# A change to a kernel

A Trainium2 kernel in raw Bass. Each change is traced through the code before it is run; then its result is given, and at the end why.

## The inputs

From the reference program:

~~~python
D_MODEL = 1024
BATCH = 1
SEQ = 256
DEPTH = 2
CHUNK = 64
LOOKBACK_CHUNKS = 8
BAND = (LOOKBACK_CHUNKS + 1) * CHUNK
N_MIXERS = 2
N_HEADS = 16
HEAD_DIM = D_MODEL // N_HEADS
MAX_REL = 128
N_REL = 2 * MAX_REL + 1
SSM_GROUP = 16
SSM_GROUPS = D_MODEL // SSM_GROUP
SSM_STATE = 64
DT_MIN = 1e-3
DT_MAX = 1e-1
N_EXPERT_GROUPS = 4
EXPERTS_PER_GROUP = 8
N_EXPERTS = N_EXPERT_GROUPS * EXPERTS_PER_GROUP
TOP_K = 2
D_EXPERT = D_MODEL // 4
RMS_EPS = 1e-6
NEG_BIG = -1e30
kernel_name = "interleaved_chunkattn_s5_hiermoe"
_drawn_inputs = setup_inputs
def setup_inputs(seed: int = 0) -> dict:
    key = jax.random.key(seed)
    ks = jax.random.split(key, 24)
    n_attn = (DEPTH + 1) // 2
    n_ssm = DEPTH // 2
    D, F = D_MODEL, D_EXPERT
    nrm = jax.random.normal
    f32 = jnp.float32
    log_step = jax.random.uniform(ks[5], (n_ssm, SSM_GROUPS), f32,
                                  float(np.log(DT_MIN)), float(np.log(DT_MAX)))
    lam_im_base = jnp.pi * jnp.arange(SSM_STATE, dtype=f32)
    return {
        "x": nrm(ks[0], (BATCH, SEQ, D), f32),
        "norm_mix": 1.0 + 0.02 * nrm(ks[1], (DEPTH, D), f32),
        "norm_ffn": 1.0 + 0.02 * nrm(ks[2], (DEPTH, D), f32),
        "norm_final": 1.0 + 0.02 * nrm(ks[3], (D,), f32),
        "attn_w_qkv": nrm(ks[4], (n_attn, D, 3 * D), f32) * D ** -0.5,
        "attn_w_o": nrm(ks[6], (n_attn, D, D), f32) * D ** -0.5,
        "attn_rel_bias": 0.1 * nrm(ks[7], (n_attn, N_HEADS, N_REL), f32),
        "ssm_lambda_re": -0.5 + 0.01 * nrm(ks[8], (n_ssm, SSM_GROUPS, SSM_STATE), f32),
        "ssm_lambda_im": lam_im_base + 0.01 * nrm(ks[9], (n_ssm, SSM_GROUPS, SSM_STATE), f32),
        "ssm_log_step": log_step,
        "ssm_b_re": nrm(ks[10], (n_ssm, SSM_GROUPS, SSM_STATE, SSM_GROUP), f32) * (2 * SSM_GROUP) ** -0.5,
        "ssm_b_im": nrm(ks[11], (n_ssm, SSM_GROUPS, SSM_STATE, SSM_GROUP), f32) * (2 * SSM_GROUP) ** -0.5,
        "ssm_c_re": nrm(ks[12], (n_ssm, SSM_GROUPS, SSM_GROUP, SSM_STATE), f32) * SSM_STATE ** -0.5,
        "ssm_c_im": nrm(ks[13], (n_ssm, SSM_GROUPS, SSM_GROUP, SSM_STATE), f32) * SSM_STATE ** -0.5,
        "ssm_d": nrm(ks[14], (n_ssm, D), f32),
        "ssm_w_out": nrm(ks[15], (n_ssm, D, 2 * D), f32) * D ** -0.5,
        "moe_w_group_router": nrm(ks[16], (DEPTH, D, N_EXPERT_GROUPS), f32) * D ** -0.5,
        "moe_b_group_router": 0.01 * nrm(ks[17], (DEPTH, N_EXPERT_GROUPS), f32),
        "moe_w_expert_router": nrm(ks[18], (DEPTH, N_EXPERT_GROUPS, D, EXPERTS_PER_GROUP), f32) * D ** -0.5,
        "moe_b_expert_router": 0.01 * nrm(ks[19], (DEPTH, N_EXPERT_GROUPS, EXPERTS_PER_GROUP), f32),
        "moe_w_gate": nrm(ks[20], (DEPTH, N_EXPERTS, D, F), f32) * D ** -0.5,
        "moe_w_up": nrm(ks[21], (DEPTH, N_EXPERTS, D, F), f32) * D ** -0.5,
        "moe_w_down": nrm(ks[22], (DEPTH, N_EXPERTS, F, D), f32) * F ** -0.5,
    }
def setup_inputs(seed=0):
    import zlib
    import numpy as np
    out = dict(_drawn_inputs(seed))
    spreads = {}
    factors = {}
    for name, (base, spread) in spreads.items():
        noise = np.random.default_rng([zlib.crc32(name.encode()), seed]).standard_normal(out[name].shape)
        drawn = base * np.exp(spread * noise) if base else spread * noise
        out[name] = __import__('jax').numpy.asarray(drawn.astype(out[name].dtype))
    for name, factor in factors.items():
        out[name] = (out[name] * factor).astype(out[name].dtype)
    return out
~~~

## The kernel

This version passes the check below. Parts that the changes do not touch are left out, as marked.

~~~python
from contextlib import ExitStack
import numpy as np
# ... lines 3 to 8 stand in the diff
AX = mybir.AxisListType
P = 128
D = 1024
T = 256
TT = T // P
KT = D // P
H, HD = 16, 64
# ... lines 16 to 19 left out
G, GC, NS = 64, 16, 64
ST = G * NS // P
Q = 8
NK = T // Q
BLK = 4
GJ = G // BLK
JP = GJ // 2
LAGS = Q + 1
EG, EPG = 4, 8
E = EG * EPG
F = D // 4
FT = F // P
CAP = 32
WINDOWS = T // CAP
ROUND = P // CAP
OCT = 2 * ROUND
QS = OCT * CAP
NO = E // OCT
# ... lines 38 to 43 left out
RING = 4
SLOT = 3 * D * F // P
REV = 2 * T - 1 - P
WCOL = D // RING
HPS = WCOL // P
UNITS = 6
MAT = D * F // P
GU = 2 * MAT
GUB, HTB, DNB = 4, 7, 5
LEAD = (Q - 1) * GC
NT = Q
SPREAD = (6, 4, 2, 0)
TOE_COPIES = 6
REGROUP = (4, 5, 7, 0)
# ... lines 58 to 64 stand in the diff
        base = (nc.sbuf_base + 63) // 64 * 64
        where = [base]
        def fixed(name, shape, dt=F32):
# ... lines 68 to 71 left out
        def sem(name):
            return ctx.enter_context(nc.semaphore(name))
# ... lines 74 to 81 left out
        q4_at = where[0]
        q4 = fixed("q4", [P, 4 * T])
        par = fixed("par", [P, 5, ST])
# ... lines 85 to 88 left out
        ident = ident_pad[:, LEAD:]
        before = fixed("before", [P, P])
# ... lines 91 to 109 left out
        gslot_o = fixed("gslot_o", [P, 1])
# ... lines 111 to 113 left out
        def at(name, shape, off, dt=F32):
            return nc.alloc_sbuf_tensor_at(name, shape, dt, offset=arena + 4 * off)
# ... lines 116 to 122 left out
        rb_row = at("rb_row", [H, NREL], 13632)
        rb_rev = at("rb_rev", [H, REV], 13952)
# ... lines 125 to 139 stand in the diff
        hid = at("hid", [P, 2, F], 7680)
        hidT = at("hidT", [P, 2, FT, P], 8192)
        gq = at("gq", [P, TT, OCT], 8704)
        gslot = at("gslot", [P, 2], 8720)
        disc = at("disc", [ST, 12, P], 17952)
# ... lines 145 to 149 left out
        wC = at("wC", [P, LAGS, 2, ST, GC], 8736)
        bbar = at("bbar", [P, 2, ST, GC], 17952)
        apw = at("apw", [P, 2, LAGS, ST], 18976)
        c_raw = at("c_raw", [P, 2, KT, 2, NS], 8736)
        b_raw = at("b_raw", [P, 2, ST, GC], 5120)
        lags = bbar[:].rearrange("p a s c -> p (a s c)")
# ... lines 156 to 185 left out
        ps = ctx.enter_context(nc.psum_tensor("ps", [P, 8, 512], F32))
# ... lines 187 to 201 left out
        tr_done, tr_evac = sem("tr_done"), sem("tr_evac")
# ... lines 203 to 208 stand in the diff
        tab_ready, tab_turned, tab_evac = (sem(n) for n in ("tab_ready", "tab_turned", "tab_evac"))
# ... lines 210 to 219 left out
        count_ready = sem("count_ready")
# ... lines 221 to 223 left out
        class MoeSems:
            def __init__(self, tag):
# ... lines 226 to 237 left out
                self.down_done = sem(f"down_done_{tag}")
                self.yh_done = sem(f"yh_done_{tag}")
                self.yl_done = sem(f"yl_done_{tag}")
                self.comb_done = sem(f"comb_done_{tag}")
# ... lines 242 to 245 left out
        spill = MoeSems("spill")
# ... lines 247 to 252 left out
        class Pass:
            def __init__(self, S, n, rounds=2, tiles=ROUND, layer=None, octet=None, buf=0):
# ... lines 255 to 261 left out
                self.pickT = pickT_o if self.spill else pickT[buf]
                self.gslot = gslot_o if self.spill else gslot
                self.gslots = 1 if self.spill else ROUND
# ... lines 265 to 270 stand in the diff
            octs = [Pass(main, NO * layer + j, layer=layer, octet=j, buf=j % 2) for j in range(NO)]
            return octs[:2] + [Pass(spill, layer, rounds=1, tiles=1, layer=layer)] + octs[2:]
# ... lines 273 to 291 left out
            return 16 * loads + (64 + 32 * layer if full is slot_full else 16 * (s == 0))
# ... lines 293 to 298 stand in the diff
        out_rows = out[0].rearrange("(k r u) d -> u r k d", r=BLK, u=TT)
# ... lines 300 to 308 left out
        def _(sp):
# ... lines 310 to 313 left out
            def load_qkv(s):
                for i in range(3):
                    sp.dma_start(ring[:, s, :].rearrange("p (i k n) -> p i k n", i=3, k=KT)[:, i],
                                 wqkv[:, :, i * D + s * WCOL:i * D + (s + 1) * WCOL]).then_inc(slot_full[s], 16)
            def load_first():
                dst = ring[:, 0, :].rearrange("p (i k n) -> p i k n", i=3, k=KT)
                sp.dma_start(dst[:, 0], wqkv[:, :, 0:WCOL]).then_inc(second_full[0], 16)
                sp.dma_start(dst[:, 1], wqkv[:, :, D:D + WCOL]).then_inc(down_full[0], 16)
                for ks in (slice(0, 3), slice(3, 6), slice(6, KT)):
                    sp.dma_start(dst[:, 2, ks], wqkv[:, ks, 2 * D:2 * D + WCOL]).then_inc(slot_full[0], 16)
# ... lines 324 to 362 left out
            def gate_up(layer, e, s, half, full, rows=slice(0, MAT)):
                src = (wg, wu)[half][:, bass.ds(E * layer + e, 1), rows].rearrange("p o n -> p (o n)")
                sp.dma_start(ring[:, s, half * MAT + rows.start:half * MAT + rows.stop], src).then_inc(full, 16)
            def down(layer, e, s, full):
                src = wd[:, bass.ds(E * layer + e, 1), :].rearrange("p o n -> p (o n)")
# ... lines 368 to 556 left out
        def _(pool):
# ... lines 558 to 563 left out
            def weigh_rows(layer):
                dst, last = (xn, xw)[layer], 2 * RING * (layer + 1)
# ... lines 566 to 577 left out
            def discretise():
# ... lines 579 to 607 left out
                G_.tensor_scalar(d[:, 7, :], t1, -1.0, float(np.pi / 2), ALU.mult, ALU.add).then_inc(disc_ready, 1)
# ... lines 609 to 616 left out
                G_.tensor_tensor(den, t1, t2, ALU.add).then_inc(disc_ready, 1)
# ... lines 618 to 623 left out
                pc(G_.tensor_tensor(t1, aim, lr, ALU.mult))
                pc(G_.tensor_tensor(t2, nre, li, ALU.mult))
# ... lines 626 to 632 stand in the diff
                fim = par[:, 1, :].unsqueeze(2).to_broadcast([P, ST, GC])
                t = tmp[:].rearrange("p (r s c) -> p r s c", r=2, c=GC)
                for r, (fa, fb, op) in enumerate(((fre, fim, ALU.subtract), (fim, fre, ALU.add))):
# ... lines 636 to 638 left out
                pool.sem_inc(disc_ready, 1)
            def powers():
# ... lines 641 to 645 left out
                while m < Q:
# ... lines 647 to 652 left out
                    pc(G_.tensor_tensor(cr, cr, t, ALU.subtract))
                    pc(G_.tensor_tensor(ci, ar, bi, ALU.mult))
                    pc(G_.tensor_tensor(t, ai, br, ALU.mult))
# ... lines 656 to 662 stand in the diff
                    if i == 1:
                        pool.wait_ge(main.down_done, 2)
                    if i == 2:
                        pool.wait_ge(main.down_done, 3)
                    lags = slice(2 * i + 1, 2 * i + 3)
# ... lines 668 to 795 left out
        def _(act):
# ... lines 797 to 850 left out
            def evac_o(hp):
                act.wait_ge(o_done, hp + 1)
                rows = ps[:, 7, 0:T].rearrange("p (t q) -> p t q", t=TT)[:, :, ::-1].rearrange("p t (k r u) -> p u r t k", r=BLK, u=TT)
# ... lines 854 to 856 left out
            for s in range(1, RING + 1):
# ... lines 858 to 867 left out
                if s == 2:
                    act.wait_ge(small_loaded, 16 * 19)
                    act.wait_ge(rev_stored, 16)
                    nc.scalar.activation(disc[:, 0, 0:2], logstep[:], ACT.Exp).then_inc(disc_curves, 1)
                if s == 3:
                    act.wait_ge(disc_ready, 1)
                    nc.scalar.activation(disc[:, 2, :], disc[:, 1, :], ACT.Exp).then_inc(disc_curves, 1)
            act.wait_ge(disc_ready, 2)
            nc.scalar.activation(disc[:, 8:10, :], disc[:, 6:8, :], ACT.Sin).then_inc(disc_curves, 1)
            def take_gathered(p, us):
                for u in us:
                    if u < p.units:
                        act.wait_ge(p.S.gath_done, p.units * p.n + u + 1)
                        if p.spill:
                            nc.scalar.copy(xg_o[:], ps[:, DNB, 0:KT * CAP].rearrange("p (c s) -> p c s", c=KT))\
                              .then_inc(p.S.xg_evac, 1)
# ... lines 884 to 889 stand in the diff
                    act.wait_ge(p.S.gath_done, 4 * p.n + u + 1)
                    nc.scalar.copy(xg[:, 4 * half:4 * half + 4, P * r:P * (r + 1)],
                                   ps[:, DNB + u % 2, :].rearrange("p (c s) -> p c s", c=4)).then_inc(p.S.xg_evac, 1)
                act.wait_ge(p.S.turn_done, p.n + 1)
                nc.scalar.copy(p.pickT[:], ps[:, 0, :].rearrange("p (r t) -> p r t", r=p.rounds)).then_inc(p.S.pt_evac, 1)
# ... lines 895 to 903 left out
            def moe_act(p, after):
                S = p.S
                slots = CAP if p.spill else P
                for r in range(p.rounds):
# ... lines 908 to 932 left out
                    if r == 0 and p.layer == 0 and p.table and p.table < 3:
                        if p.table == 2:
                            act.wait_ge(wb_stored, 16 * 1)
# ... lines 936 to 951 stand in the diff
            def moe_start(p):
                take_gathered(p, range(4))
                take_turned(p)
            def layer_moe(layer):
                nc.scalar.activation(unread[:], ones[:, 0:1], ACT.Sqrt)
                for g in range(4):
                    tt, half = divmod(g, 2)
# ... lines 959 to 963 left out
                for tt in range(TT):
                    act.wait_ge(rows_ready, 3 * layer + tt + 1)
                    nc.scalar.activation(xn[:, tt, :], (xn, xw)[layer][:, tt, :], ACT.Copy, scale=small[:, 6, tt:tt + 1]).then_inc(xn_ready, 1)
                act.wait_ge(exps_ready, 2 * layer + 1)
# ... lines 968 to 973 stand in the diff
                most = act.value_load(count_i[0:1, layer:layer + 1], min_val=0, max_val=T)
# ... lines 975 to 990 left out
            def take_outputs(h):
                dst = yT[:].rearrange("p (b f) (u r k) -> p f r u b k", f=2, u=TT, r=BLK)[:, h]
                for b in range(2):
                    act.wait_ge(yT_turned, 2 * h + b + 1)
                    src = ps[:, BANK[4 + 2 * h + b], :].rearrange("p (r u b k) -> p r u b k", r=2, u=TT, b=BLK)
# ... lines 996 to 999 left out
            def copy_down(l):
                down = GC * (Q - 1 - l)
                step = P if l == 7 else 64 if l == 3 else 32
                for r0 in range(0, P - down, step):
                    nc.scalar.copy(toe(l, slice(r0 + down, r0 + down + step)), lags[r0:r0 + step]).then_inc(u_evac_a, 1)
# ... lines 1005 to 1039 left out
        def _(dve):
# ... lines 1041 to 1252 left out
            def overflow(layer):
# ... lines 1254 to 1272 left out
                V.tensor_copy(count_i[:, layer:layer + 1], top).then_inc(count_ready, 1)
# ... lines 1274 to 1280 left out
                dve.wait_ge(count_ready, layer + 1)
            def take_gslot(p):
                dve.wait_ge(p.S.turn_done, p.n + 1)
                if p.spill:
                    V.tensor_copy(gslot_o[:], ps[:, HTB, 256:257]).then_inc(p.S.gslot_ready, 1)
                    return
                for h in range(ROUND):
                    part = slice(CAP * h, CAP * (h + 1))
                    V.tensor_copy(gslot[part, :], ps[part, HTB, 256 + h:256 + h + OCT + ROUND + 1:OCT + ROUND]).then_inc(p.S.gslot_ready, 1)
            def add_combined(p, units):
                order = (0, 2, 1, 3) if p.closes(p.rounds - 1) else range(4)
                for u in units:
                    tt, h = divmod(u, 2)
                    dve.wait_ge(p.S.comb_done, 4 * p.n + order.index(u) + 1)
# ... lines 1295 to 1298 left out
                    V.tensor_tensor(xs, xs, add, ALU.add).then_inc(p.S.x_added, 1)
# ... lines 1300 to 1305 stand in the diff
                    make_pick(next_pick, group_of(next_pick.octet))
                for r in range(p.rounds):
# ... lines 1308 to 1316 left out
                    if r == 0 and p.layer == 0:
                        if p.table and p.table < 3:
# ... lines 1319 to 1349 stand in the diff
                    return
                add_combined(p, (1, 3) if p.closes(p.rounds - 1) else range(4))
                dve.wait_ge(S.x_added, S.x0 + 4 * p.n + 4)
            def place_factors():
                dve.wait_ge(main.gath_done, 4 * NO)
                lk(V.memset(place_l[:], 0.0))
                lk(V.tensor_reduce(chunk_of[:].unsqueeze(2), ident.rearrange("p (r k) -> p k r", r=BLK), AX.X, ALU.add))
                lk(V.tensor_reduce(block_of[:].unsqueeze(2), ident.rearrange("p (r k) -> p r k", r=BLK), AX.X, ALU.add))
                for tt in range(TT):
# ... lines 1359 to 1377 stand in the diff
                for par_g, bank in enumerate(banks):
                    ins = V.tensor_tensor(bbar[:, par_g, JP * i:JP * (i + 1), :],
                                          ps[:, bank, 0:JP * GC].rearrange("p (j c) -> p j c", c=GC), dsk[:, :, par_g, :], ALU.add)
# ... lines 1381 to 1390 left out
            def layer_moe(layer):
# ... lines 1392 to 1401 left out
                with dve.If(most > CAP):
                    W = more[layer]
                    if layer:
                        dve.wait_ge(rows_ready, 6)
                        dve.wait_ge(main.comb_done, 4 * 2 * NO)
                        for tt in range(TT):
                            V.tensor_copy(x[:, tt, 512:D], ps[:, 2 * tt + 1, :]).then_inc(main.x_added, 1)
# ... lines 1409 to 1423 left out
                    if layer:
                        for tt in range(TT):
                            V.tensor_tensor(xh[:, tt, :], x[:, tt, 0:512], normw[:, 0:512], ALU.mult).then_inc(W.window, 1)
                            V.tensor_copy(ps[:, 2 * tt + 1, :], x[:, tt, 512:D]).then_inc(W.x_added, 1)
# ... lines 1428 to 1431 left out
            def chunk_norm():
# ... lines 1433 to 1446 left out
                V.tensor_scalar(ms, ss, 1.0 / D, EPS, ALU.mult, ALU.add).then_inc(ms_ready, 1)
# ... lines 1448 to 1453 left out
                lk(V.tensor_scalar(t0, t1, -0.5, 1.5, ALU.mult, ALU.add))
# ... lines 1455 to 1461 stand in the diff
                    V.tensor_tensor(uT[:, 4 * b:4 * (b + 1)].rearrange("p j (b k) -> p (j b) k", k=NK),
# ... lines 1463 to 1518 left out
        def _(pe):
            mm = nc.tensor.matmul
            def turn_first():
                for g in range(4):
                    tt, half = divmod(g, 2)
# ... lines 1524 to 1532 left out
            def turn_rows(layer):
                for g in range(4):
                    tt, half = divmod(g, 2)
# ... lines 1536 to 1565 left out
            def scores(hp):
# ... lines 1567 to 1569 left out
                for h in range(2):
                    rows = slice(HD * h, HD * (h + 1))
# ... lines 1572 to 1585 left out
            def mix(hp):
# ... lines 1587 to 1590 left out
                for h in range(2):
                    rows = slice(HD * h, HD * (h + 1))
                    vv = v[:, (hp // HPS) % 2]
                    cols = slice(HD * (2 * (hp % HPS) + h), HD * (2 * (hp % HPS) + h + 1))
# ... lines 1595 to 1647 left out
            def router(layer):
                pe.wait_ge(disc_ready, 1)
                for tt in range(TT):
                    pe.wait_ge(tr_evac, 4 * (layer + 1) + 2 * (tt + 1))
                    for kt in range(KT):
                        ins = mm(ps[:, 5, tt * NR:(tt + 1) * NR], xnT[:, kt, tt * P:(tt + 1) * P], router_w[:, layer, kt, :],
# ... lines 1654 to 1659 stand in the diff
                mm(ps[:, 3, E:2 * E], ones[:], sel[:, 0, :], start=False, stop=True).then_inc(rank_done, 1)
                mm(ps[:, HTB, 0:E], ones[:], sel[:, 0, :], start=True, stop=False)
                mm(ps[:, HTB, 0:E], ones[:], sel[:, 1, :], start=False, stop=True).then_inc(rank_done, 1)
                keep_warm(6, WARM["ranks"])
                pe.wait_ge(xn_ready, 4 * layer + 4)
            def gather(p, us, halves=False):
                for u in us:
# ... lines 1667 to 1670 left out
                    if p.spill:
                        cs, n, cols = range(KT), CAP, pick_o
                    else:
                        cs, n, cols = range(2 * u, 2 * u + 2), QS, pick
                    if halves:
                        cs, n, part = range(4 * (u % 2), 4 * (u % 2) + 4), P, slice(ROUND * (u // 2), ROUND * (u // 2 + 1))
# ... lines 1677 to 1690 left out
            def turn_pick(p, bank=GUB):
                rows = slice(0, p.rows)
# ... lines 1693 to 1704 left out
            def moe_start(p):
# ... lines 1706 to 1723 stand in the diff
                        ins = nc.tensor.transpose(ps[:, bank + st // 2, (2 * (st % 2) + r) * P:(2 * (st % 2) + r + 1) * P],
                                                  wbt[:, st, r].rearrange("p m c -> p (m c)"), ident)
                ins.then_inc(tab_turned, 1)
            def lag_products(i, banks):
                pe.wait_ge(tab_ready, i + 1)
                for st in range(JP):
                    for r in range(2):
                        for par_g, bank in enumerate(banks):
                            rows = slice(NS * par_g, NS * (par_g + 1))
# ... lines 1733 to 1735 left out
            def regroup(blocks, done=None):
                for r in range(BLK):
                    here = slice(NK * r, NK * (r + 1))
                    for b in blocks:
                        for tt in range(TT):
                            half = 256 * (TT - 1 - tt)
# ... lines 1742 to 1745 left out
            def spread(some):
                for i in some:
# ... lines 1748 to 1750 left out
                    mm(ps[:, BANK[4 + i % 4], :], ident_pad[:, GC * l:GC * l + P],
                       lags[:, 512 * (i % 2):512 * (i % 2 + 1)], start=True, stop=True).then_inc(toe_done, 1)
# ... lines 1753 to 1764 left out
            def moe_pe(p, before_p, after, passed=None):
                S, rows = p.S, slice(0, p.rows)
# ... lines 1767 to 1832 left out
                def turn_hidden(r):
                    pe.wait_ge(S.hid_ready, p.k + r + 1)
                    for j in range(FT):
                        if p.spill:
                            for h in range(ROUND):
                                part = slice(CAP * h, CAP * (h + 1))
# ... lines 1839 to 1843 left out
                def down_product(r):
                    pe.wait_ge(S.hT_evac, p.k + r + 1)
                    loaded(r, down_full)
                    for j in range(FT if p.spill else 0):
                        for h in range(ROUND):
                            w = ring[:, 0, GU:SLOT].rearrange("p (j d) -> p j d", j=FT)[:, j, 256 * h:256 * (h + 1)]
                            ins = mm(ps[CAP * h:CAP * (h + 1), DNB, 0:256], hidT[:, r, j, 0:CAP], w,
                                     start=(j == 0), stop=(j == FT - 1), tile_position=(0, CAP * h))
                    thirds = p.layer and p.closes(r)
# ... lines 1853 to 1859 stand in the diff
                            for b in cols:
                                for h in range(p.tiles):
# ... lines 1862 to 1869 left out
                                    ins = mm(ps[CAP * h:CAP * (h + 1), DNB + b, :], hidT[:, r, j, CAP * h:CAP * (h + 1)], w,
# ... lines 1871 to 1881 stand in the diff
                    if passed:
                        pe.wait_ge(S.down_done, p.k + r + 1)
                        pe.sem_inc(passed, 1)
                def down_quarter(r, col, bank):
                    for j in range(FT):
                        for h in range(ROUND):
                            w = ring[:, h, GU:SLOT].rearrange("p (j d) -> p j d", j=FT)[:, j, col:col + 256]
                            ins = mm(ps[CAP * h:CAP * (h + 1), bank, 0:256], hidT[:, r, j, CAP * h:CAP * (h + 1)], w,
                                     start=(j == 0), stop=(j == FT - 1), tile_position=(0, CAP * h))
# ... lines 1891 to 1897 stand in the diff
                def combine(r, units=range(4)):
                    if p.spill:
                        for tt in range(TT):
# ... lines 1901 to 1916 stand in the diff
                else:
                    pe.wait_ge(S.xg_evac, p.units * (p.n + 1))
                    pe.wait_ge(S.pt_evac, p.n + 1)
                for r in range(p.rounds):
                    final = r == p.rounds - 1
                    if p.layer and p.closes(r):
                        pe.wait_ge(before_p.S.x_added, 4 * before_p.n + 4)
                        for tt in range(TT):
                            mm(ps[:, 2 * tt + 1, :], ident, x[:, tt, 512:D], start=True, stop=False)
                    if r:
                        pe.wait_ge(S.hid_ready, p.k + r)
# ... lines 1928 to 1935 stand in the diff
                        turn_chunk_inputs(0)
                    if not p.spill and not (r == 0 and before_p and gate_early(before_p)) and not (r and gate_ahead_of_down(p)):
# ... lines 1938 to 1957 stand in the diff
                        turn_chunk_inputs(0)
                    if r == 0 and opens:
# ... lines 1960 to 1965 stand in the diff
                        gate_up(r, 1, S.gu_done)
# ... lines 1967 to 1972 left out
                    if final and after:
                        gather(after, (2, 3))
                        pe.wait_ge(after.S.xg_evac, after.units * (after.n + 1))
                        if after.spill:
                            block_gate_up(after.layer, after.S.gu_done)
                    if r == 0 and p.layer == 0 and p.table and p.table < 3:
                        pe.wait_ge(before_p.S.x_added, 4 * before_p.n + 4)
# ... lines 1980 to 1996 left out
                    if r == 0:
# ... lines 1998 to 2004 stand in the diff
                            pe.wait_ge(tab_evac, 2 * p.table)
# ... lines 2006 to 2009 left out
                if p.layer == 0 and p.closes(p.rounds - 1):
# ... lines 2011 to 2021 stand in the diff
                if layer:
# ... lines 2023 to 2028 left out
                for before_p, p, after in zip([None] + passes[:-1], passes, passes[1:] + [None]):
                    moe_pe(p, before_p, after)
                    if not before_p:
                        pe.wait_ge(count_ready, layer + 1)
# ... lines 2033 to 2063 left out
            def cols(j):
# ... lines 2065 to 2101 left out
            def earlier_chunks(h):
                for r in range(2):
                    pe.wait_ge(xk_ready, 2 * h + r + 1)
                    for i in range(JP // 2):
                        for b in range(BLK):
                            for par_g in range(2):
                                jp = JP // 2 * h + i
                                st = JP * b + jp
                                rows = slice(NS * par_g, NS * (par_g + 1))
# ... lines 2111 to 2174 left out
~~~

## The check

Each version is built for the chip and then run in the instruction-level simulator with its race detector on. The run must end, and the outputs must be finite and agree with the reference within bounds. A version can fail by a data race, a semaphore race, a deadlock, NaN or inf, wrong values, a read of memory that it has not written, or a refusal by the build. The simulator fills memory that was never written with NaN and refuses most reads of bytes that still belong to an earlier tile.

## Change 1, to the kernel above

~~~diff
--- before.py
+++ after.py
@@ -3,6 +3,7 @@
 import concourse.bass as bass
 from concourse import mybir
 F32 = mybir.dt.float32
+F32R = mybir.dt.float32r
 I32 = mybir.dt.int32
 ALU = mybir.AluOpType
 ACT = mybir.ActivationFunctionType
@@ -58,7 +59,7 @@
 BANK = (0, 4, 5, 7, 1, 2, 3, 6)
 EARLY_SPREAD = 3
 FIRST_HEADS = 4
-WARM = {"start": 2, "choice": (5, 3), "ranks": 1, "regrouping": 1, "last lags": 4}
+WARM = {"start": 2, "choice": (2, 3), "ranks": 1, "regrouping": 1, "last lags": 4}
 def trunk_program(nc, a, out):
     ctx = ExitStack()
     with ctx:
@@ -125,15 +126,17 @@
         rs_row = at("rs_row", [P, T], 15104)
         rs_diag = at("rs_diag", [P, TT, P], 15360)
         normw_0 = at("normw_0", [P, KT], 15616)
-        def over(name, shape, offset):
-            return nc.alloc_sbuf_tensor_at(name, shape, F32, offset=offset)
+        def over(name, shape, offset, dt=F32):
+            return nc.alloc_sbuf_tensor_at(name, shape, dt, offset=offset)
         taken = nc.alloc_sbuf_tensor_at("taken", [P, E], I32, offset=route_at + 4 * 5 * TT * E)
         xn = at("xn", [P, TT, D], 0)
         xg = at("xg", [P, KT, QS], 2048)
-        y_sb = at("y_sb", [P, 2, D], 4096)
+        y_split = at("y_split", [P, 2, D], 4096, F32R)
+        y_whole = at("y_whole", [P, D], 4096)
         xw = at("xw", [P, TT, D], 4096)
         pick = at("pick", [P, TT, OCT, CAP], 6144)
-        pickT = [at("pickT0", [P, 2, T], 6656), over("pickT1", [P, 2, T], q4_at)]
+        pickT = [at("pickT0", [P, 2, T], 6656, F32R), over("pickT1", [P, 2, T], q4_at, F32R)]
+        pickT_last = over("pickT_last", [P, 2, T], q4_at)
         pickT_o = over("pickT_o", [P, 1, T], q4_at + 2048)
         xg_o = over("xg_o", [P, KT, CAP], q4_at + 3072)
         sg = at("sg", [P, 2, F], 7168)
@@ -203,6 +206,7 @@
         qkv_done, qkv_evac = sem("qkv_done"), sem("qkv_evac")
         disc_ready, disc_curves, inv_ready = sem("disc_ready"), sem("disc_curves"), sem("inv_ready")
         const_turned, const_evac = sem("const_turned"), sem("const_evac")
+        par_evac = sem("par_evac")
         wb_stored, wb_loaded = sem("wb_stored"), sem("wb_loaded")
         maps_loaded, regrouped = sem("maps_loaded"), sem("regrouped")
         toe_done = sem("toe_done")
@@ -265,6 +269,10 @@
                 self.table = None if self.spill else (None, 1, 2, 3)[octet or 0]
             def closes(self, r):
                 return self.octet == NO - 1 and r == 1
+            def left(self, r):
+                return 2 * (self.k + r) + 1
+            def taken_out(self, r):
+                return self.k + r + 1 if self.spill else 2 * (self.k + r) + 2
             def downs(self, r):
                 return self.k + r + 1 + (self.layer if self.octet is not None else 0)
         def layer_passes(layer):
@@ -293,6 +301,8 @@
         def odd_gates(layer, turn):
             return layer == 1 and turn >= 3 and turn % 2 == 1
         odd_gate = [ahead_gu[1][:, 0:MAT], ahead_gu[1][:, MAT:], ahead_gu_next[:, 0:MAT], ahead_gu_next[:, MAT:]]
+        def turned_map(bank, part, g2):
+            return ps[part, bank, :].rearrange("p (s g c) -> p s g c", g=2, c=GC)[:, :, g2, :]
         def toe(l, part=slice(0, P)):
             return ring[part, l // 2, GU + D * (l % 2):GU + D * (l % 2 + 1)]
         norms = [a["norm_mix"][0], a["norm_ffn"][0], a["norm_mix"][1], a["norm_ffn"][1], a["norm_final"]]
@@ -626,7 +636,7 @@
                 pc(G_.tensor_tensor(t1, t1, t2, ALU.subtract))
                 G_.tensor_tensor(d[:, 1, :], t1, inv, ALU.mult).then_inc(disc_ready, 1)
             def discrete_inputs():
-                pool.wait_ge(const_evac, 1)
+                pool.wait_ge(par_evac, 1)
                 pool.wait_ge(maps_loaded, 16 * 8)
                 pool.wait_ge(main.gu_done, 1)
                 fre = par[:, 0, :].unsqueeze(2).to_broadcast([P, ST, GC])
@@ -656,7 +666,8 @@
                     pc(G_.tensor_tensor(ci, ci, t, ALU.add))
                     m *= 2
             def chunk_outputs(pairs):
-                pool.wait_ge(const_evac, 2)
+                pool.wait_ge(par_evac, 2)
+                pool.wait_ge(const_evac, 1)
                 for i in pairs:
                     if i == 0:
                         pool.wait_ge(main.gu_done, 2)
@@ -884,6 +895,15 @@
                         else:
                             nc.scalar.copy(xg[:, 2 * u:2 * u + 2, :], ps[:, DNB + u % 2, :].rearrange("p (c s) -> p c s", c=2))\
                               .then_inc(p.S.xg_evac, 1)
+            def take_constants():
+                act.wait_ge(const_turned, 2)
+                nc.scalar.copy(par[:], ps[:, 0, 0:5 * ST].rearrange("p (j s) -> p j s", j=5)).then_inc(par_evac, 1)
+                act.wait_ge(const_turned, 3)
+                for half in range(2):
+                    for g2 in range(2):
+                        part = slice(NS * g2, NS * (g2 + 1))
+                        ins = nc.scalar.copy(wC[part, 0, 0, 16 * half:16 * (half + 1)], turned_map(1 + half, part, g2))
+                ins.then_inc(par_evac, 1)
             def take_first(p):
                 for u in range(4):
                     r, half = divmod(u, 2)
@@ -936,16 +956,20 @@
                         take_table(p.table)
                     act.wait_ge(S.down_done, p.downs(r))
                     act.wait_ge(S.gslot_ready, p.gslots * (p.n + 1))
-                    if r == 1 and (p.layer, p.octet) == (0, 0):
-                        act.wait_ge(disc_ready, 5)
                     if p.spill:
                         for h in (0, 1):
                             part = slice(CAP * h, CAP * (h + 1))
-                            ins = nc.scalar.activation(y_sb[part, r, 256 * h:256 * (h + 1)], ps[part, DNB, 0:256], ACT.Copy,
+                            ins = nc.scalar.activation(y_whole[part, 256 * h:256 * (h + 1)], ps[part, DNB, 0:256], ACT.Copy,
                                                        scale=gslot_o[part, 0:1])
                         ins.then_inc(S.yh_done, 1)
                     else:
-                        nc.scalar.activation(y_sb[:, r, 0:512], ps[:, DNB, :], ACT.Copy,
+                        nc.scalar.activation(y_split[:, 0, 0:512], ps[:, DNB, :], ACT.Copy,
+                                             scale=p.gslot[:, r:r + 1]).then_inc(S.yh_done, 1)
+                        if p.closes(r) and p.layer:
+                            continue
+                        if p.closes(r):
+                            act.wait_ge(S.down_done, p.downs(r) + 1)
+                        nc.scalar.activation(y_split[:, 0, 512:D], ps[:, DNB + 1, :], ACT.Copy,
                                              scale=p.gslot[:, r:r + 1]).then_inc(S.yh_done, 1)
                 if after and not early:
                     take_turned(after)
@@ -968,6 +992,8 @@
                 nc.scalar.activation(gexp[:], gexp[:], ACT.Exp).then_inc(exps_done, 1)
                 act.wait_ge(exps_ready, 2 * layer + 2)
                 nc.scalar.activation(small[:, 9, :], small[:, 8, :], ACT.Exp).then_inc(exps_done, 1)
+                if not layer:
+                    take_constants()
                 passes = layer_passes(layer)
                 take_first(passes[0])
                 act.wait_ge(count_ready, layer + 1)
@@ -1300,6 +1326,10 @@
             def hidden(p, r, wide):
                 dve.wait_ge(p.S.silu_done, p.k + r + 1)
                 V.tensor_tensor(hid[:, r, 0:wide], sg[:, r, 0:wide], ps[:, GUB, wide:2 * wide], ALU.mult).then_inc(p.S.hid_ready, 1)
+            def rest_of(p, r, half):
+                cols = slice(512 * half, 512 * (half + 1))
+                return V.scalar_tensor_tensor(out=y_split[:, 1, cols], in0=ps[:, DNB + half, :], scalar=p.gslot[:, r:r + 1],
+                                              in1=y_split[:, 0, cols], op0=ALU.mult, op1=ALU.subtract)
             def moe_dve(p, after, next_pick=None):
                 S = p.S
                 if next_pick:
@@ -1319,31 +1349,34 @@
                             take_table(p.table, (GUB, HTB))
                     if r == 0:
                         dve.wait_ge(S.gslot_ready, p.gslots * (p.n + 1))
+                    if r == 0 and (p.layer, p.octet) == (0, 0):
+                        dve.wait_ge(disc_ready, 5)
+                    if not p.spill:
+                        dve.wait_ge(S.yh_done, p.left(r))
+                        rest_of(p, r, 0).then_inc(S.yl_done, 1)
                     if p.closes(r):
                         add_combined(p, (0, 2))
                     dve.wait_ge(S.down_done, p.downs(r) + p.closes(r))
-                    if r == 1 and (p.layer, p.octet) == (0, 0):
-                        dve.wait_ge(disc_ready, 5)
                     if p.spill:
                         for h in (2, 3):
                             part = slice(CAP * h, CAP * (h + 1))
-                            ins = V.tensor_scalar(y_sb[part, r, 256 * h:256 * (h + 1)], ps[part, DNB, 0:256], gslot_o[part, 0:1],
+                            ins = V.tensor_scalar(y_whole[part, 256 * h:256 * (h + 1)], ps[part, DNB, 0:256], gslot_o[part, 0:1],
                                                   None, ALU.mult)
                         ins.then_inc(S.yl_done, 1)
                     elif p.layer and p.closes(r):
-                        V.tensor_scalar(y_sb[:, r, 512:768], ps[:, DNB + 1, 0:256], p.gslot[:, r:r + 1], None, ALU.mult)\
+                        V.tensor_scalar(y_whole[:, 512:768], ps[:, DNB + 1, 0:256], p.gslot[:, r:r + 1], None, ALU.mult)\
                          .then_inc(S.yl_done, 1)
                         dve.wait_ge(S.down_done, p.downs(r) + 2)
-                        V.tensor_scalar(y_sb[:, r, 768:D], ps[:, DNB, 0:256], p.gslot[:, r:r + 1], None, ALU.mult)\
+                        V.tensor_scalar(y_whole[:, 768:D], ps[:, DNB, 0:256], p.gslot[:, r:r + 1], None, ALU.mult)\
                          .then_inc(S.yl_done, 1)
                     else:
-                        V.tensor_scalar(y_sb[:, r, 512:D], ps[:, DNB + 1, :], p.gslot[:, r:r + 1], None, ALU.mult)\
-                         .then_inc(S.yl_done, 1)
+                        dve.wait_ge(S.yh_done, p.taken_out(r))
+                        rest_of(p, r, 1).then_inc(S.yl_done, 1)
                     if r == 0 and p.layer == 0 and p.octet == 0:
                         take_constants()
                 if after:
-                    dve.wait_ge(S.yl_done, p.k + p.rounds)
-                    dve.wait_ge(S.yh_done, p.k + p.rounds)
+                    dve.wait_ge(S.yl_done, p.taken_out(p.rounds - 1))
+                    dve.wait_ge(S.yh_done, p.taken_out(p.rounds - 1))
                     take_gslot(after)
                 if p.layer and p.closes(p.rounds - 1):
                     dve.wait_ge(S.x_added, 4 * p.n + 2)
@@ -1359,19 +1392,11 @@
                     lk(V.tensor_copy(place_l[:, tt, :, TT - 1 - tt, :],
                                      block_of[:, ::-1].unsqueeze(2).to_broadcast([P, BLK, GC])))
             def take_constants():
-                dve.wait_ge(const_turned, 2)
-                V.tensor_copy(par[:], ps[:, HTB, 0:5 * ST].rearrange("p (j s) -> p j s", j=5)).then_inc(const_evac, 1)
-                dve.wait_ge(const_turned, 3)
-                for r in range(2):
-                    for half in range(2):
-                        for g2 in range(2):
-                            part = slice(NS * g2, NS * (g2 + 1))
-                            src = ps[part, 2 * r + half, :].rearrange("p (s g c) -> p s g c", g=2, c=GC)[:, :, g2, :]
-                            rows = slice(16 * half, 16 * (half + 1))
-                            if r == 0:
-                                ins = V.tensor_copy(wC[part, 0, 0, rows], src)
-                            else:
-                                ins = V.tensor_scalar(wC[part, 0, 1, rows], src, -1.0, None, ALU.mult)
+                dve.wait_ge(const_turned, 4)
+                for half in range(2):
+                    for g2 in range(2):
+                        part = slice(NS * g2, NS * (g2 + 1))
+                        ins = V.tensor_scalar(wC[part, 0, 1, 16 * half:16 * (half + 1)], turned_map(2 + half, part, g2), -1.0, None, ALU.mult)
                 ins.then_inc(const_evac, 1)
             def take_lags(i, banks):
                 dve.wait_ge(tab_turned, i + 1)
@@ -1455,7 +1480,7 @@
                 lk(V.tensor_tensor(rs, r0, t0, ALU.mult))
                 for tt in range(TT):
                     V.tensor_scalar(rs_chunk[:, tt, :], chunk_of[:], rs[:, tt:tt + 1], None, ALU.mult).then_inc(xn_ready, 1)
-                dve.wait_ge(const_turned, 4)
+                dve.wait_ge(const_turned, 5)
                 lk(V.tensor_copy(rsT[:], ps[:, 6, 0:NK]))
                 for b in range(4):
                     dve.wait_ge(u_turned, b + 1)
@@ -1654,6 +1679,8 @@
                                  start=(kt == 0), stop=(kt == KT - 1))
                 ins.then_inc(logit_done, 1)
                 keep_warm(6, WARM["choice"][layer])
+                if not layer:
+                    turn_constants()
                 pe.wait_ge(sel_ready, layer + 1)
                 mm(ps[:, 3, 0:E], before[:], sel[:, 0, :], start=True, stop=True)
                 mm(ps[:, 3, E:2 * E], before[:], sel[:, 1, :], start=True, stop=False)
@@ -1706,18 +1733,18 @@
                 picked(p)
                 gather(p, range(4))
                 turn_pick(p)
+            def turn_map(r, bank):
+                for i in range(KT):
+                    ins = nc.tensor.transpose(ps[:, bank + i // 4, (i % 4) * P:(i % 4 + 1) * P],
+                                              c_raw[:, r, i].rearrange("p u n -> p (u n)"), ident)
+                ins.then_inc(const_turned, 1)
             def turn_constants():
-                pe.wait_ge(count_ready, 1)
                 pe.wait_ge(maps_loaded, 16 * 8)
                 pe.wait_ge(disc_ready, 4)
                 for j, src in enumerate((4, 1, 2, 9, 8)):
-                    ins = nc.tensor.transpose(ps[:, HTB, j * ST:(j + 1) * ST], disc[:, src, :], ident[0:ST, 0:ST])
+                    ins = nc.tensor.transpose(ps[:, 0, j * ST:(j + 1) * ST], disc[:, src, :], ident[0:ST, 0:ST])
                 ins.then_inc(const_turned, 1)
-                for r in range(2):
-                    for i in range(KT):
-                        ins = nc.tensor.transpose(ps[:, 2 * r + i // 4, (i % 4) * P:(i % 4 + 1) * P],
-                                                  c_raw[:, r, i].rearrange("p u n -> p (u n)"), ident)
-                ins.then_inc(const_turned, 1)
+                turn_map(0, 1)
             def turn_chunk_inputs(bank):
                 for st in range(8):
                     for r in range(2):
@@ -1853,7 +1880,6 @@
                     for cols in () if p.spill else ((0,),) if thirds else ((0,), (1,)) if p.closes(r) else ((0, 1),):
                         if cols == (1,):
                             ins.then_inc(S.down_done, 1)
-                            pe.wait_ge(S.yh_done, p.k + r + 1)
                             combine(r, (0, 2))
                             pe.wait_ge(x_loaded, 16 * (1 + BLK) + 16 * RING * (p.layer + 1))
                         for j in range(FT):
@@ -1871,11 +1897,10 @@
                                              start=(j == 0), stop=(j == FT - 1), tile_position=(0, CAP * h))
                     ins.then_inc(S.down_done, 1)
                     if thirds:
-                        pe.wait_ge(S.yh_done, p.k + r + 1)
                         combine(r, (0, 2))
                         pe.wait_ge(x_loaded, 16 * (1 + BLK) + 16 * RING * 2)
                         down_quarter(r, 512, DNB + 1)
-                        pe.wait_ge(S.yl_done, p.k + r + 1)
+                        pe.wait_ge(S.yl_done, p.left(r) + 1)
                         combine_quarter(r, 512)
                         pe.wait_ge(rb_loaded, 48 + 16 * RING)
                         down_quarter(r, 768, DNB)
@@ -1891,7 +1916,7 @@
                     ins.then_inc(S.down_done, 1)
                 def combine_quarter(r, col):
                     for tt in range(TT):
-                        ins = mm(ps[:, 2 * tt + 1, col - 512:col - 256], p.pickT[rows, r, tt * P:(tt + 1) * P], y_sb[rows, r, col:col + 256],
+                        ins = mm(ps[:, 2 * tt + 1, col - 512:col - 256], pickT_last[:, r, tt * P:(tt + 1) * P], y_whole[:, col:col + 256],
                                  start=False, stop=(col == 768))
                         if col == 768:
                             ins.then_inc(S.comb_done, 1)
@@ -1901,16 +1926,19 @@
                             for h in range(ROUND):
                                 part = slice(CAP * h, CAP * (h + 1))
                                 ins = mm(ps[:, h, 256 * tt:256 * (tt + 1)], p.pickT[part, 0, tt * P:(tt + 1) * P],
-                                         y_sb[part, 0, 256 * h:256 * (h + 1)], start=True, stop=True, tile_position=(CAP * h, 0))
+                                         y_whole[part, 256 * h:256 * (h + 1)], start=True, stop=True, tile_position=(CAP * h, 0))
                                 if tt:
                                     ins.then_inc(S.comb_done, 1)
                         return
-                    for u in units:
-                        tt, b = divmod(u, 2)
-                        ins = mm(ps[:, u, :], p.pickT[rows, r, tt * P:(tt + 1) * P], y_sb[rows, r, 512 * b:512 * (b + 1)],
-                                 start=(r == 0 and not (p.layer and p.closes(1) and b)), stop=(r == p.rounds - 1))
-                        if r == p.rounds - 1:
-                            ins.then_inc(S.comb_done, 1)
+                    for half, part_done in enumerate((S.yh_done, S.yl_done)):
+                        pe.wait_ge(part_done, p.taken_out(r) if 1 in units else p.left(r))
+                        for u in units:
+                            tt, b = divmod(u, 2)
+                            opens_bank = r == 0 and half == 0 and not (p.layer and p.closes(1) and b)
+                            ins = mm(ps[:, u, :], p.pickT[:, r, tt * P:(tt + 1) * P], y_split[:, half, 512 * b:512 * (b + 1)],
+                                     start=opens_bank, stop=(r == p.rounds - 1 and half == 1))
+                            if r == p.rounds - 1 and half == 1:
+                                ins.then_inc(S.comb_done, 1)
                 opens = p.layer is not None and p.octet == 0
                 if opens:
                     pe.wait_ge(S.xg_evac, 4 * p.n + 1)
@@ -1928,8 +1956,8 @@
                         if opens:
                             pe.wait_ge(S.xg_evac, 4 * p.n + 4)
                     if r == 1 and p.layer == 0 and p.octet == NO - 1:
-                        pe.wait_ge(S.yh_done, p.k + r)
-                        pe.wait_ge(S.yl_done, p.k + r)
+                        pe.wait_ge(S.yh_done, p.taken_out(r - 1))
+                        pe.wait_ge(S.yl_done, p.taken_out(r - 1))
                         keep_warm(GUB, WARM["last lags"])
                         lag_products(3, (DNB, DNB + 1)).then_inc(tab_turned, 1)
                         pe.wait_ge(before_p.S.x_added, 4 * before_p.n + 4)
@@ -1938,20 +1966,20 @@
                         loaded(r, slot_full)
                         gate_up(r, 0, S.first_done)
                     if r:
-                        pe.wait_ge(S.yh_done, p.k + r)
-                        pe.wait_ge(S.yl_done, p.k + r)
+                        pe.wait_ge(S.yh_done, p.taken_out(r - 1))
+                        pe.wait_ge(S.yl_done, p.taken_out(r - 1))
                         if before_p:
                             pe.wait_ge(before_p.S.x_added, 4 * before_p.n + 4)
                         elif passed:
                             pe.wait_ge(S.x_added, 4 * p.n + 4)
                         if p.layer == 0 and not p.table:
-                            pe.wait_ge(const_evac, 2)
+                            pe.wait_ge(const_evac, 1)
                         if p.layer == 0 and p.closes(r):
                             pe.wait_ge(tab_evac, 8)
                         combine(r - 1)
                     elif before_p:
-                        pe.wait_ge(before_p.S.yh_done, before_p.k + before_p.rounds)
-                        pe.wait_ge(before_p.S.yl_done, before_p.k + before_p.rounds)
+                        pe.wait_ge(before_p.S.yh_done, before_p.taken_out(before_p.rounds - 1))
+                        pe.wait_ge(before_p.S.yl_done, before_p.taken_out(before_p.rounds - 1))
                     if r == 0 and p.layer == 0 and p.table == 3:
                         lag_products(2, (DNB, DNB + 1))
                         pe.wait_ge(before_p.S.x_added, 4 * before_p.n + 4)
@@ -1960,6 +1988,8 @@
                         gather(p, (2, 3), halves=True)
                         picked(p)
                         pe.wait_ge(count_ready, p.layer + 1)
+                        if not p.layer:
+                            pe.wait_ge(par_evac, 1)
                         turn_pick(p, 0)
                     if not p.spill:
                         loaded(r, second_full)
@@ -1998,7 +2028,8 @@
                         if opens:
                             pe.wait_ge(S.pt_evac, p.n + 1)
                             if p.layer == 0:
-                                turn_constants()
+                                pe.wait_ge(par_evac, 2)
+                                turn_map(1, 2)
                         if p.spill:
                             pe.wait_ge(before_p.S.x_added, 4 * before_p.n + 4)
                         if p.layer == 0 and p.table:
@@ -2011,11 +2042,12 @@
                     pe.wait_ge(S.x_added, 4 * p.n + 2)
                     regroup((0, 1))
                 if p.layer and p.closes(p.rounds - 1):
-                    pe.wait_ge(S.yl_done, p.k + p.rounds + 1)
+                    pe.wait_ge(S.yl_done, p.left(p.rounds - 1) + 2)
                     combine_quarter(p.rounds - 1, 768)
                     return
-                pe.wait_ge(S.yh_done, p.k + p.rounds)
-                pe.wait_ge(S.yl_done, p.k + p.rounds)
+                if p.spill:
+                    pe.wait_ge(S.yh_done, p.taken_out(p.rounds - 1))
+                    pe.wait_ge(S.yl_done, p.taken_out(p.rounds - 1))
                 combine(p.rounds - 1, (1, 3) if p.closes(p.rounds - 1) else range(4))
             branch_at = {}
             def layer_moe(layer):
~~~

### Trace

1. Hunks in order.
 - `F32R` is added. `WARM["choice"]` goes from (5, 3) to (2, 3).
 - `y_sb` becomes `y_split` [P,2,D] F32R and `y_whole` [P,D] F32, both at arena word 4096. `pickT` becomes F32R, and `pickT_last` (F32) lies over `pickT[1]`.
 - New: semaphore `par_evac`; counts `left` and `taken_out`; view `turned_map`.
 - Pool waits `par_evac` 1 in `discrete_inputs`, and `par_evac` 2 plus `const_evac` 1 in `chunk_outputs`.
 - ACT gains `take_constants` (banks 0, 1, 2), writes `y_split[:, 0]` in two halves, and drops its `disc_ready` 5 wait.
 - DVE gains `rest_of`, moves `disc_ready` 5 to r = 0, and keeps only the imaginary map in `take_constants`. The chunk norm waits `const_turned` 5.
 - PE moves `turn_constants` into `router(0)` (banks 0 to 2) and runs `turn_map(1, 2)` in the first octet. `combine` runs two halves. Its waits move to `taken_out`/`left`.

2. Counts for `yh_done` and `yl_done`. Main passes have two rounds; take k = 0 for the first, as the old waits `p.k + r + 1` imply. Octet 0, r = 0: `left` is 1 and `taken_out` is 2; r = 1: 3 and 4. ACT increments yh after columns 0:512 and after 512:D, so 1, 2, 3, 4. DVE increments yl after `rest_of(p, r, 0)` and `rest_of(p, r, 1)`, the same values. Spill increments each once, and `taken_out` gives `k + r + 1`. These agree.

3. Closing rounds. In layer 0, `combine(r, (0, 2))` has no 1 in units, so it waits `left(r)` on both semaphores. DVE issues `rest_of(p, r, 0)` before `add_combined(p, (0, 2))`, so no cycle arises. ACT then waits `downs(r) + 1`, the second column block's increment, and the final `(1, 3)` call waits `taken_out`. In layer 1, ACT takes `continue` after one yh increment. DVE gives left, left+1 (512:768) and left+2 (768:D). PE waits `left(r) + 1` for `combine_quarter(r, 512)` and `left(...) + 2` for 768. No later main pass needs the missing yh increment.

4. Do single-buffered `y_split` writes overtake the previous round's reads? `combine(r - 1)` stands in the `if r:` part, ahead of the second gate product, and so ahead of `down_product(r)` on PE. ACT writes only after `down_done >= downs(r)`, and DVE only after ACT's yh. The Trainium skill's TensorE page states that MATMULs start and complete in program order, so `down_done` implies the old reads ended. Across passes the final `combine` precedes the next pass's down product. Closed.

5. Bank conflicts on DNB (5) and DNB+1 (6). In the main rounds outside layer 1's closing one, ACT reads bank 5, increments yh to `left`, then reads 6. In the main rounds outside layer 1's closing one, DVE reads 5 after `left` and 6 after `taken_out`. The two engines never share a bank. From one round of `layer_passes` to the next, PE's use of 5 or 6 follows `pe.wait_ge(S.yl_done, p.taken_out(r - 1))` or the `before_p` form. The layer 1 `down_quarter(r, 768, DNB)` follows `left(r) + 1` on yl, so `rest_of` has left bank 5.

6. Aliases at word 4096. `b_raw` is 1024 words at 5120, exactly `y_split[:, 1]`. Pool reads it in `discrete_inputs`, ending with `pool.sem_inc(disc_ready, 1)`, the fifth. The residual is first written at r = 0, after DVE's moved `dve.wait_ge(disc_ready, 5)`. ACT's `y_split[:, 0]` ends at 5120, so dropping its wait is sound. Can that DVE wait hang? Pool needs `par_evac` 1 (ACT, before `take_first`), the loaded maps and `main.gu_done` 1, which PE gives before the first down product. Nothing printed there depends on DVE's later work.

7. `y_whole[:, 512:D]` in the last round covers `y_split[:, 0, 512:D]`. That part was last read by `combine(0)`, before the last round's down products. `combine(r, (0, 2))` reads only columns 0:512 of both halves. No overlap is live.

8. Arithmetic and operand rules. `rest_of` computes ps·gslot − y0, and `combine` adds y0 and the residual under the same pick. Opening is `r == 0 and half == 0`, so the second half accumulates. For layer 1's closing octet, banks 1 and 3 are seeded by the identity product before `combine(0)`, and `opens_bank` is false there. In layer 0's closing octet `comb_done` fires on half 1 in unit order 0, 2 then 1, 3, as `order.index(u)` expects. Only `in0` is in PSUM, so one PSUM input. Both matmul operands are F32R and are written under F32R names: `p.pickT` by the ACT copy, `y_split` by ACT and DVE. `combine_quarter` has both in F32. `pickT_last` matches octet 3, whose buf is 1, and 0/1 values survive either dtype.

9. `const_turned`: the old waits 2, 3, 4 put one increment earlier. Now parameters give 2, map 0 gives 3, map 1 gives 4, and the later chunk turn 5; ACT waits 2 and 3, DVE 4, and the chunk norm 5. Consistent.

10. Bytes of the maps. `c_raw[:, 0]` is words 8736 to 9760 and `c_raw[:, 1]` is 9760 to 10784. ACT writes `wC[:, 0, 0]` (8736 to 9248) after 3, when map 0 was read. DVE writes 9248 to 9760 after 4. Pool's further lags wait for `const_evac` 1, after map 1 was read. `disc` under `bbar` and `apw` is released by `par_evac` 1.

11. Banks 0 to 3. PE writes 0, 1, 2 after `tr_evac` 4 in the router. `turn_pick(p, 0)` waits `par_evac` 1. `turn_map(1, 2)` waits `par_evac` 2 before overwriting bank 2; bank 3 held ranks, whose consumer precedes the pick and count. `combine(0)` waits `const_evac` 1, when DVE has left 2 and 3. The earlier users of banks 0 to 2 stand in lines left out.

12. Could the moved `maps_loaded` and `disc_ready` 4 waits in the router block? `disc_ready` comes from pool with ACT's Sin and DVE's inverse. ACT's Sin precedes `layer_moe` in the printed order. The load's issue point and the inverse's position are left out, so no cycle is shown. ACT's `const_turned` wait follows `exps_ready`, while PE turns before its `sel_ready` wait; no loop there.

13. Weighing: no fault follows from printed lines. The riskiest new access is the residual write over `b_raw`, closed by the r = 0 `disc_ready` 5 wait; the main uncertainty is the early map wait. The forecast is a pass.

Verdict before the run: it passes the check (chance of passing: 77 in 100).

### Result

The version read memory that it had not written, or went out of bounds.

~~~text
RuntimeError: Attempt to read data for sbuf tensor pickT_last_102 (id: 59) accessed memory that's potentially conflicting with
  - pickT1_101 (line 130, 
~~~

## Trying a fix

The refused read is of `pickT_last`; its bytes belong to `pickT1`, and the message is cut after that name's line number. Both names start at `q4_at`. ACT fills the pick of the last octet (buf 1) through `p.pickT`, the F32R name, and nothing writes `pickT_last`. In layer 1's closing round `combine_quarter` reads `pickT_last`, so the simulator finds bytes that it holds as another tensor's. The change's new alias sets it off; trace step 9's neighbour, step 8, weighed only the values. A repair can give the exact-F32 quarter products an F32 pick written under its own name, while `combine` keeps the F32R one. `pickT_o` has the room, its spill readers being done by then. ACT can copy round 1 there and signal PE. `y_whole` needs no such repair: each printed read follows writes by that name.

~~~diff
--- before.py
+++ after.py
@@ -137,5 +137,4 @@
         pick = at("pick", [P, TT, OCT, CAP], 6144)
         pickT = [at("pickT0", [P, 2, T], 6656, F32R), over("pickT1", [P, 2, T], q4_at, F32R)]
-        pickT_last = over("pickT_last", [P, 2, T], q4_at)
         pickT_o = over("pickT_o", [P, 1, T], q4_at + 2048)
         xg_o = over("xg_o", [P, KT, CAP], q4_at + 3072)
@@ -967,4 +966,6 @@
                                              scale=p.gslot[:, r:r + 1]).then_inc(S.yh_done, 1)
                         if p.closes(r) and p.layer:
+                            act.wait_ge(S.pt_evac, p.n + 1)
+                            nc.scalar.copy(pickT_o[:, 0, :], p.pickT[:, r, :]).then_inc(S.yh_done, 1)
                             continue
                         if p.closes(r):
@@ -1902,4 +1903,5 @@
                         down_quarter(r, 512, DNB + 1)
                         pe.wait_ge(S.yl_done, p.left(r) + 1)
+                        pe.wait_ge(S.yh_done, p.taken_out(r))
                         combine_quarter(r, 512)
                         pe.wait_ge(rb_loaded, 48 + 16 * RING)
@@ -1917,5 +1919,5 @@
                 def combine_quarter(r, col):
                     for tt in range(TT):
-                        ins = mm(ps[:, 2 * tt + 1, col - 512:col - 256], pickT_last[:, r, tt * P:(tt + 1) * P], y_whole[:, col:col + 256],
+                        ins = mm(ps[:, 2 * tt + 1, col - 512:col - 256], pickT_o[:, 0, tt * P:(tt + 1) * P], y_whole[:, col:col + 256],
                                  start=False, stop=(col == 768))
                         if col == 768:
~~~

The quarter products now read F32 bytes that ACT wrote as `pickT_o`, after PE's wait for `yh_done` at `taken_out(r)`. The closing round thus gives two `yh_done` increments, like every other main round. The spill's reads precede this octet's down product on PE, so ACT's wait on `down_done` orders the overwrite. Risks are a left-out user of `pickT_o`'s bytes, ACT's read of an F32R tensor, and rounding or bounds in the tail that the refusal hid. Chance of passing: 77 in 100.

The patched version passed the check.

The run confirms that the quarter products may read a pick written under its own name; the patched version was not run on a chip. It cures the refusal, but the old operand held the same 0/1 values, so it adds an ACT copy and a PE wait that the values did not need. The 512 quarter's combine now waits for that copy. Step 8 did not weigh "only the values": it also matched the octet's `buf`.

## Why change 1 failed

The rule that decides the case is in the check: "refuses most reads of bytes that still belong to an earlier tile". The simulator goes by the tensor that last wrote the bytes, so equal address and value do not make a read through another tensor legal. Before the change the rule was kept because `combine_quarter` read `p.pickT`, the name that ACT's copy writes.

For this octet `moe_pe` already waits `pe.wait_ge(S.pt_evac, p.n + 1)` before its rounds, so a chip would likely have read the right bytes either way.

The trace in hindsight. Step 8 went wrong. It says "`pickT_last` matches octet 3, whose buf is 1, and 0/1 values survive either dtype". It checked address and value and assumed that equal bytes make a legal read; it never asked which line writes those bytes under the new name. The declaration and the `combine_quarter` hunk are the only two printed places with that name. Set beside the check's sentence, that was enough to forecast a refused read.

The same step named the writers of the F32R pair, `p.pickT` and `y_split`, but for `combine_quarter` it checked the dtype, the buffer and the values, and named no writer of `pickT_last`. Step 13's "no fault follows from printed lines" was therefore false: it named the `b_raw` overlap as the riskiest access and passed over the read of a new name that has no printed writer. Step 1 had noted that `pickT_last` lies over `pickT[1]`.

Two smaller slips did not bear on the result. Step 5's "The two engines never share a bank" holds for the main rounds only: in the spill ACT and DVE both read bank `DNB`, on different 32-partition quadrants. Step 11's `tr_evac` 4 is miscounted: `4 * (layer + 1) + 2 * (tt + 1)` gives 6 and then 8 in layer 0, which is a stronger wait.

To carry over. When a change adds a second tensor over the bytes of an existing one, whatever its dtype, look for a write under the new name of the bytes that each of its reads takes; this simulator tracks bytes by tensor, so matching address and values do not suffice.
